# A change to a kernel

A Trainium2 kernel in Tile. Each change is traced through the code before it is run; then its result is given, and at the end why.

## The inputs

From the reference program:

~~~python
D_MODEL = 1024
BATCH = 1
SEQ = 256
DEPTH = 2
GRID_W = 64
MEM_LEN = 256
HEAD_DIM = 64
Q_BLOCK = 128
ROPE_THETA = 10000.0
LN_EPS = 1e-5
RMS_EPS = 1e-6
NA_HEADS = 4
NA_ROWS = 8
NA_COLS = 16
GQA_HEADS = 8
GQA_KV_HEADS = 2
GQA_GROUP = GQA_HEADS // GQA_KV_HEADS
MLA_HEADS = 4
MLA_Q_RANK = 256
MLA_KV_RANK = 128
MLA_NOPE = 64
MLA_ROPE = 32
MLA_V = 64
N_BRANCH = 3
A_WIDTH = NA_HEADS * HEAD_DIM
B_WIDTH = GQA_HEADS * HEAD_DIM
C_WIDTH = MLA_HEADS * MLA_V
IN_SPLITS = (A_WIDTH, A_WIDTH, A_WIDTH,
             B_WIDTH, GQA_KV_HEADS * HEAD_DIM, GQA_KV_HEADS * HEAD_DIM,
             MLA_Q_RANK, MLA_KV_RANK, MLA_ROPE,
             N_BRANCH * D_MODEL)
IN_COLS = sum(IN_SPLITS)
MEM_HEADS = 4
MEM_HEAD_DIM = D_MODEL // MEM_HEADS
D_FF = ((8 * D_MODEL // 3 + 127) // 128) * 128
N_EXPERTS = 8
TOP_K = 2
N_DENSE = (DEPTH + 1) // 2
N_MOE = DEPTH // 2
ALPHA = (2 * DEPTH) ** 0.25
BETA = (8 * DEPTH) ** -0.25
ATT_HEADS = D_MODEL // HEAD_DIM
MAX_REACH = 2048
def setup_inputs(seed=0):
    out = dict(first_inputs(seed))
    for name, value in second_inputs(seed + 1).items():
        if name != "x":
            out[name + "_2"] = value
    return out
def setup_inputs(seed=0):
    import zlib
    import numpy as np
    out = dict(_drawn_inputs(seed))
    spreads = {}
    factors = {'na_rpb': 2.83,
     'gqa_q_norm': 8.0,
     'gqa_k_norm': 8.0,
     'mla_q_norm': 4.377,
     'mla_kv_norm': 3.814,
     'ssm_a_re_2': 200.0,
     'ssm_glu_b_2': 8.0,
     'ssm_a_im_2': 30.76,
     'ssm_log_dt_2': 34.648,
     'ssm_b_re_2': 42.792,
     'ssm_b_im_2': 42.856,
     'ssm_c_re_2': 43.44,
     'ssm_c_im_2': 42.568}
    for name, (base, spread) in spreads.items():
        noise = np.random.default_rng([zlib.crc32(name.encode()), seed]).standard_normal(out[name].shape)
        drawn = base * np.exp(spread * noise) if base else spread * noise
        out[name] = jnp.asarray(drawn.astype(out[name].dtype))
    for name, factor in factors.items():
        out[name] = (out[name] * factor).astype(out[name].dtype)
    return out
~~~

## The kernel

This version passes the check below. Parts that the changes do not touch are left out, as marked.

~~~python
import math
from contextlib import ExitStack, contextmanager, nullcontext
import numpy as np
import concourse.bass as bass
import concourse.tile as tile
from concourse import mybir
from concourse.bass import ds, ts
F32 = mybir.dt.float32
F32R = mybir.dt.float32r
I32 = mybir.dt.int32
BF16 = mybir.dt.bfloat16
AF = mybir.ActivationFunctionType
ALU = mybir.AluOpType
AX = mybir.AxisListType
PSUM = bass.MemoryType.PSUM
P = 128
T = 256
D = 1024
DEPTH = 2
ALPHA = (2 * DEPTH) ** 0.25
LN_EPS = 1e-5
RMS_EPS = 1e-6
D_FF = 2816
NE = 8
NEG = -1e30
RAW, WHL, LNF = 6, 4, 2
QB = "naqk"
MSHARE, ESHARE = 0, 3
OSHARE = 0
PGA = False
# ... lines 31 to 44 stand in the diff
GXW = 1
GSAT = (4, 5)
SP = (4, 4, 4, 6)
SSMAT = (1, 2, 3, 4, 5, 6, 7)
SSMC = (1, 4)
XR, RR = 4, 2
ER, EX, EL, EY = 3, 1, 5, 24
EARLY = ([(0, i) for i in range(4, 9)] + [(ER, i) for i in range(5)] + [(EL, 0), (EL, 1)],
         [(EX, 16), (EX, 17), (0, EY)])
def AFF(nc):
    return nc.gpsimd
def ROTE(nc):
    return nc.vector
def SSE(nc):
    return nc.gpsimd
def NRM(nc):
    return nc.vector
HT = 128
C_LNG, C_LNB = 0, 56
C_MQ, C_MKV = 112, 116
C_PRE = 118
C_PSC = 134
C_D, C_GB = 150, 154
C_N = 158
class Cat:
    def __init__(self, *xs):
        self.at = [(x, k) for x in xs for k in range(x[0].shape[1])]
    def __getitem__(self, i):
        return _CatPart(self, i)
class _CatPart:
    def __init__(self, cat, i):
        self.cat, self.i = cat, i
    def __getitem__(self, key):
        x, k = self.cat.at[key[1]]
        return x[self.i][(key[0], k) + tuple(key[2:])]
class Net:
    def __init__(self, ctx, tc, I):
        self.tc, self.nc, self.I = tc, tc.nc, I
        nc = self.nc
        E = ctx.enter_context
        self.const = E(tc.tile_pool(name="const", bufs=1))
        self.rawpool, self.rawat = E(tc.tile_pool(name="raw", bufs=RAW)), dict(tag="raw")
        self.wh = E(tc.tile_pool(name="wh", bufs=WHL))
        self.wl = E(tc.tile_pool(name="wl", bufs=WHL))
        self.keep = E(tc.tile_pool(name="keep", bufs=1))
        self.act = None
        self.sm = E(tc.tile_pool(name="sm", bufs=2))
        self.pm = E(tc.tile_pool(name="pm", bufs=3, space=PSUM))
        self.pt = E(tc.tile_pool(name="pt", bufs=2, space=PSUM))
        self.ready = {}
        self.turn = self.share = self.spare = 0
        self.after = None
        self.step = None
        self.ring, self.ringat = None, -1
        self.cst = {}
        for n in ("ident", "pp"):
            t = self.const.tile(list(I[n].shape), F32, name=n)
            nc.sync.dma_start(t, I[n])
            self.cst[n] = t
        self.ident = self.cst["ident"]
        self.pp = self.cst["pp"]
    @contextmanager
    def phase(self, name):
        with self.tc.tile_pool(name=name, bufs=1, reuse_waits="tile") as p:
            old, self.act = self.act, p
            yield p
            self.act = old
    def mmps(self, name="ps", tag="ps"):
        return self.pm.tile([P, 512], F32, tag=tag, name=name, bufs={"ps": 3, "sc": 2, "pv": 1}[tag])
    def tps(self, name="tp"):
        return self.pt.tile([P, 512], F32, tag="tp", name=name)
    def bcast(self, row, n, tag, bufs=1):
        t = self.keep.tile([P, n], F32, tag=tag, name=tag, bufs=bufs)
        self.rowload(t, row)
        return t
    def rsqrt(self, out, var, n, eps, scale=1.0):
# ... lines 121 to 123 left out
        v.tensor_scalar(ve, var, scale, eps, op0=ALU.mult, op1=ALU.add)
# ... lines 125 to 127 left out
        for _ in range(3):
# ... lines 129 to 134 left out
    def fetch(self, src, name="w"):
        k, n = src.shape
        raw = None
# ... lines 138 to 140 left out
        if raw is None:
# ... lines 142 to 146 left out
    def wtile(self, src, name="w"):
# ... lines 148 to 150 left out
        raw = self.ready.pop((src.tensor.name, src.offset), None)
        if raw is None:
# ... lines 153 to 155 left out
        after = None
# ... lines 157 to 159 left out
        queue = self.tc.issue_after(after.ins) if after else nullcontext()
        H = self.wh.tile([P, kb, n], F32R, tag="wh", name=f"{name}_h")
        L = self.wl.tile([P, kb, n], F32R, tag="wl", name=f"{name}_l")
# ... lines 163 to 172 left out
    def split(self, src, H, L, scale=None):
        nc = self.nc
        if scale is None:
            ins = nc.scalar.copy(H, src)
            nc.vector.tensor_tensor(L, src, H.bitcast(F32), op=ALU.subtract)
        else:
            ins = nc.scalar.activation(H, src, AF.Copy, scale=scale)
            nc.vector.scalar_tensor_tensor(L, src, scale, H.bitcast(F32), op0=ALU.mult, op1=ALU.subtract)
        return ins
    def mm3(self, ps, sH, sL, mH, mL, first, last, skip=False):
        mm = self.nc.tensor.matmul
        mm(ps, sH, mH, start=first, stop=False, skip_group_check=skip)
        mm(ps, sL, mH, start=False, stop=False, skip_group_check=skip)
        mm(ps, sH, mL, start=False, stop=last, skip_group_check=skip)
    def xT(self, kb, tag, bufs=1):
# ... lines 188 to 190 left out
        H = pool.tile([P, kb, T], F32R, tag=tag + "h", name=tag + "h", bufs=bufs)
        L = pool.tile([P, kb, T], F32R, tag=tag + "l", name=tag + "l", bufs=bufs)
        return H, L
    def lin_tok(self, x, w, c0, n, evac, name="w", tag="ps", lag=False):
# ... lines 195 to 197 left out
        ps = [self.mmps(tag=tag) for _ in range(2)]
# ... lines 199 to 204 left out
        for a in steps:
            H, L = self.wtile(w[a * P:min(kb, a + 2) * P, c0:c0 + n], name)
            go(0, a, H, L)
            if a in tail:
                late.append((1, a, H, L))
# ... lines 210 to 226 left out
    def feat_mm(self, x, w, c0, outs, name="w", bank=False):
        n = len(outs) - 1
        kb = w.shape[0] // P
        for a in range(0, kb, 4):
            b = min(kb, a + 4)
            H, L = self.wtile(w[a * P:b * P, c0:c0 + P * len(outs)], name)
# ... lines 233 to 236 left out
    def transpose_to(self, src, x, k0, half, nblk, gcol=None, bcol=None, scale=None):
        nc = self.nc
        xH, xL = x
        for a in range(0, nblk, 4):
# ... lines 241 to 247 left out
            if gcol is None:
                self.split(src3, hh, ll, scale)
            elif bcol is None:
                for k in range(a, b):
                    self.evacuated = self.split(src3[:, k - a], hh[:, k - a], ll[:, k - a], gcol[:, k:k + 1])
            else:
                f = self.sm.tile([P, 4, P], F32, tag="lnf", name="lnf", bufs=LNF)
                for k in range(a, b):
                    g, o = gcol[:, k:k + 1], bcol[:, k:k + 1]
                    if k - a < 3:
                        self.evacuated = nc.scalar.activation(f[:, k - a], src3[:, k - a], AF.Identity, scale=g,
                                                              bias=o)
# ... lines 260 to 266 left out
    def ln_stats(self, r, st=None):
# ... lines 268 to 271 left out
        if st is None:
# ... lines 273 to 278 left out
    def ln_scale(self, r, rs, nb):
        self.nc.scalar.activation(r[:, :512], r[:, :512], AF.Identity, scale=rs, bias=nb)
        self.nc.vector.tensor_scalar(r[:, 512:], r[:, 512:], rs, nb, op0=ALU.mult, op1=ALU.add)
    def layer_norm(self, r, idx, half, x):
        _, rs, nb = self.ln_stats(r)
        self.ln_scale(r, rs, nb)
        self.transpose_to(r, x, 0, half, 8, self.pp[:, C_LNG + 8 * idx:], self.pp[:, C_LNB + 8 * idx:])
    def affine(self, rs, idx, hs):
        v = self.nc.vector
        for c in range(2):
            sl = ts(c, 512)
            g = self.bcast(self.I["lng"][idx, sl], 512, "lngt")
            b = self.bcast(self.I["lnb"][idx, sl], 512, "lnbt")
            for r, h in zip(rs, hs):
                AFF(self.nc).tensor_tensor(h[:, sl], r[:, sl], g, op=ALU.mult)
                AFF(self.nc).tensor_tensor(h[:, sl], h[:, sl], b, op=ALU.add)
    def rowload(self, t, row):
        src = bass.AP(tensor=row.tensor, offset=row.offset, ap=[[0, P], [1, t.shape[-1]]])
        self.nc.sync.dma_start(t, src)
    def rtile(self):
        return self.keep.tile([P, D], F32, tag="rt", name="rt", bufs=2)
# ... lines 300 to 323 left out
    def residual(self, x, w, idx):
        r = self.residual_sum(x, w)
        xo = self.xT(8, "x")
        for t in range(2):
            self.layer_norm(r[t], idx, t, xo)
        self.affine(r, idx, self.h)
        return xo
    def att_scores(self, q, k):
        ps = self.mmps("sc", "sc")
# ... lines 333 to 337 left out
    def att_probs(self, ps, scale, bias=None, pr=None):
        nc, v = self.nc, self.nc.vector
        if pr is None:
# ... lines 341 to 345 left out
        if bias is not None:
            for i in range(2):
                v.tensor_tensor_reduce(pr[:, i], src[:, i], bias[:, i], scale, -3e38, op0=ALU.add, op1=ALU.max,
                                       accum_out=mx[:, i:i + 1])
            src, scale = pr, 1.0
        else:
            v.tensor_reduce(mx, src, axis=AX.X, op=ALU.max)
        v.tensor_scalar(ng, mx, -scale, None, op0=ALU.mult)
        for i in range(2):
            nc.scalar.activation(pr[:, i], src[:, i], AF.Exp, scale=scale, bias=ng[:, i:i + 1],
# ... lines 356 to 360 left out
    def att_pT(self, pr, parts=None):
# ... lines 362 to 367 left out
        if parts:
            pT = [self.act.tile([P, 2, T], F32R, tag=n, name=n, bufs=4) for n in parts]
            self.split(tp, *pT)
# ... lines 371 to 375 left out
        ps = self.mmps("pv", "pv")
# ... lines 377 to 399 left out
    def hybrid(self, x, l):
        nc, v, act = self.nc, self.nc.vector, self.act
        I = self.I
# ... lines 403 to 423 left out
        for t in range(2):
# ... lines 425 to 428 left out
            nc.scalar.activation(sq, cz[:, :256], AF.Square, scale=1.0 / 16, accum_out=ss[:, 0:1])
            nc.scalar.activation(sq[:, :128], cz[:, 256:], AF.Square, scale=128 ** -0.5, accum_out=ss[:, 1:2])
# ... lines 431 to 433 left out
            self.transpose_to(cz, cx, 0, t, 2, gcol=self.pp[:, C_MQ + 2 * l:])
            self.transpose_to(cz[:, 256:], cx, 2, t, 1, gcol=self.pp[:, C_MKV + l:])
# ... lines 436 to 456 left out
            for src, dst in ((qc[t], qcT), (kc[t], kcT)):
                tp = self.tps()
                for h in range(4):
                    nc.tensor.transpose(tp[:96, ts(h, P)], src[:, h], self.ident)
                nc.scalar.copy(dst[:, :, ts(t, P)], tp[:96].rearrange("p (b q) -> p b q", q=P))
        self.lin_tok(x, w, 512, 512, ev(0, 512), name="wb")
        self.lin_tok(x, w, 1024, 512, ev(512, 512), name="wb")
        yT = self.xT(8, "x")
        def attend(pairs, y0, scale, bias=None):
            def finish(b, hs, pTs):
                o = self.att_pv([vv for _, _, vv in hs], pTs)
                self.split(o, yT[0][:, y0 + b], yT[1][:, y0 + b])
            for b, hs in enumerate(pairs):
                pTs = []
                for i, (q, k, _) in enumerate(hs):
                    pr = None
                    if bias is not None:
                        pr = act.tile([P, 2, T], F32, tag="pr", name="nab", bufs=4)
                        nc.sync.dma_start(pr, bias[2 * b + i].rearrange("(t q) k -> q t k", q=P))
                    pTs.append(self.att_pT(self.att_probs(self.att_scores([q], [k]), scale, pr, pr)))
                finish(b, hs, pTs)
        def hv(f, h):
            return [f[t][:, h * 64:h * 64 + 64] for t in range(2)]
        za = [z[t][:, 0:256] for t in range(2)]
        zv = [z[t][:, 896:1024] for t in range(2)]
        na = [[(qkT[64 * i:64 * i + 64, b], qkT[64 * i:64 * i + 64, 2 + b], hv(za, 2 * b + i)) for i in range(2)]
              for b in range(2)]
        attend(na, 0, 1.0, I["nab"][l])
        qb = act.tile([P, 4, T], F32, tag=QB, name="qb")
        kb = act.tile([P, T], F32, tag="kb", name="kb")
        for t in range(2):
            qk = z[t][:, 256:896].rearrange("p (h d) -> p h d", d=64)
            sq = act.tile([P, 10, 64], F32, tag="scrA", name="gsq")
            ss = self.sm.tile([P, 10], F32, tag="gss", name="gss")
            rr = self.sm.tile([P, 10], F32, tag="grr", name="grr")
            nc.scalar.activation(sq, qk, AF.Square)
            v.tensor_reduce(ss, sq, axis=AX.X, op=ALU.add)
            self.rsqrt(rr, ss, 10, RMS_EPS, 1.0 / 64)
            v.tensor_tensor(sq, qk, rr.unsqueeze(2).to_broadcast([P, 10, 64]), op=ALU.mult)
            v.tensor_tensor(sq[:, :8], sq[:, :8], gn[:, 0:1].to_broadcast([P, 8, 64]), op=ALU.mult)
            v.tensor_tensor(sq[:, 8:], sq[:, 8:], gn[:, 1:2].to_broadcast([P, 2, 64]), op=ALU.mult)
            qr = qk
            tmp = act.tile([P, 2, 10, 32], F32, tag="scrC", name="gtmp")
            self.rope(qr, sq, cosb[:, t], sinb[:, t], 32, tmp)
            tp = self.tps()
            for b in range(4):
                nc.tensor.transpose(tp[:, ts(b, P)], qr[:, 2 * b:2 * b + 2, :].rearrange("p h d -> p (h d)"), self.ident)
            nc.scalar.copy(qb[:, :, ts(t, P)], tp.rearrange("p (b q) -> p b q", q=P))
            tp = self.tps()
            nc.tensor.transpose(tp[:, :P], qr[:, 8:10, :].rearrange("p h d -> p (h d)"), self.ident)
            nc.scalar.copy(kb[:, ts(t, P)], tp[:, :P])
        def gq(h):
            r = slice(64 * (h // 4), 64 * (h // 4) + 64)
            return (qb[r, h % 4], kb[r], hv(zv, h // 4))
        ml = [[(qcT[:, 2 * b + i], kcT[:, 2 * b + i], [vc[t][:, 2 * b + i] for t in range(2)]) for i in range(2)]
              for b in range(2)]
        attend(ml, 6, 96 ** -0.5)
        attend([[gq(2 * b), gq(2 * b + 1)] for b in range(4)], 2, 0.125)
        gt, mg, mx = {}, [], []
        def gates(br, c):
            for t in range(2):
                gt[br, c, t] = act.tile([P, 512], F32, tag=f"gt{t}", name=f"gt{t}", bufs=3)
            self.lin_tok(x, w, 1952 + 1024 * br + 512 * c, 512,
                         lambda t, ps: nc.scalar.activation(gt[br, c, t], ps, AF.Tanh, scale=0.5), name="wg")
        def project(br, nm, k0, kn, c):
            def ev_p(t, ps):
                g, m = gt[br, c, t], mg[t][:, ts(c, 512)]
# ... lines 524 to 531 stand in the diff
        def more(n):
            for _ in range(n):
                if todo:
                    gates(*todo.pop(0))
        more(3)
        mg.extend((self.rtile(), self.rtile()))
        for br in BRO:
            nm, k0, kn = branches[br]
            if br == BRO[2]:
                mx = self.xT(8, "x")
            for c in range(2):
                project(br, nm, k0, kn, c)
                if br == BRO[2]:
                    for t in range(2):
                        self.transpose_to(mg[t][:, ts(c, 512)], mx, 4 * c, t, 4, scale=0.5)
                more(1)
        return mx
    def mem_x(self, tag):
        x = self.xT(8, tag)
        self.mem = self.act
        m = self.act.tile([P, 2, D], F32, tag="mraw", name="mraw")
        self.nc.sync.dma_start(m, self.I["mem"].rearrange("(t p) c -> p t c", p=P))
        for t in range(2):
            self.transpose_to(m[:, t], x, 0, t, 8)
        return x
    def memory_k(self, l, memx, part):
        if part == 0:
            self.km = [self.kvp.tile([P, 8, T], F32R, tag="km" + q, name="km" + q) for q in "hl"]
        k = self.km
        self.lin_feat(memx, self.I["mem_wkv"][l], 256 * part, 256,
                      lambda b, ps: self.split(ps, *(a[:, 2 * part + b] for a in k)), name="wmk")
    def memory_v(self, l, memx, c0, n):
        if c0 == 0:
            self.vm = [self.act.tile([P, 2, D], F32R, tag="vm" + q, name="vm" + q) for q in "hl"]
        vm = self.vm
        self.lin_tok(memx, self.I["mem_wkv"][l], D + c0, n,
                     lambda t, ps: self.split(ps, *(a[:, t, c0:c0 + n] for a in vm)), name="wmv")
    def fill(self, memx, l, items, spare=0):
        self.spare = spare
        for i in items:
            if isinstance(i, tuple):
                self.memory_v(l, memx, *i)
            else:
                self.memory_k(l, memx, i)
        self.spare = 0
    def memory_attention(self, x, l, memx):
        nc, act = self.nc, self.act
        I = self.I
        self.fill(memx, l, FILL[l][0], SP[0])
        q = [self.mem.tile([P, 8, T], F32R, tag="mraw", name="qmh"), act.tile([P, 8, T], F32R, tag="qml", name="qml")]
        self.lin_feat(x, I["mem_wq"][l], 0, D, lambda b, ps: self.split(ps, q[0][:, b], q[1][:, b]), name="wmq")
        yT = self.xT(8, "x")
        pTs = []
        for h in range(4):
            ps = self.mmps("sc", "sc")
            for t in range(2):
                for j in range(2):
                    b = 2 * h + j
                    self.mm3(ps[:, ts(t, T)], q[0][:, b, ts(t, P)], q[1][:, b, ts(t, P)], self.km[0][:, b],
                             self.km[1][:, b], j == 0, j == 1)
            pTs.append(self.att_pT(self.att_probs(ps, 1.0 / 16), ("pTh", "pTl")))
        self.fill(memx, l, FILL[l][1])
        for h in range(4):
            ps = self.mmps("pv", "pv")
            for j in range(2):
                for kb in range(2):
                    vs = [a[:, kb, h * 256 + j * P:h * 256 + j * P + P] for a in self.vm]
                    self.mm3(ps[:, ts(j, T)], *vs, pTs[h][0][:, kb], pTs[h][1][:, kb], kb == 0, kb == 1)
            self.split(ps.rearrange("p (j q) -> p j q", q=T), yT[0][:, 2 * h:2 * h + 2], yT[1][:, 2 * h:2 * h + 2])
        return yT
    def ffn(self, x, l):
# ... lines 603 to 605 left out
        for c in range(11):
# ... lines 607 to 609 left out
            for j, ps in enumerate(pss):
# ... lines 611 to 613 left out
                self.split(s, hid[0][:, 2 * c + j], hid[1][:, 2 * c + j])
        return self.residual(hid, self.I["ffn_w_down"][0], 3 + 3 * l)
    def moe_setup(self, idx):
# ... lines 617 to 624 left out
        rr = act.tile([P, 8, NE], F32, tag="rtr", name="rtr")
        nc.sync.dma_start(rr, self.I["moe_router"][0].rearrange("(k p) e -> p k e", p=P))
        self.rgb = act.tile([P, 8, 2, NE], F32, tag="rgb", name="rgb")
        for i, c in enumerate((C_LNG, C_LNB)):
            col = self.pp[:, c + 8 * idx:c + 8 * idx + 8].unsqueeze(2).to_broadcast([P, 8, NE])
            v.tensor_tensor(self.rgb[:, :, i], rr, col, op=ALU.mult)
        ps = self.mmps("rsum", "pv")
        for k in range(8):
            nc.tensor.matmul(ps[:, :2 * NE], self.cst["ones"], self.rgb[:, k].rearrange("p i e -> p (i e)"),
                             start=(k == 0), stop=(k == 7))
        self.rsum = act.tile([P, 2, NE], F32, tag="rsum", name="rsum")
        v.tensor_copy(self.rsum, ps[:, :2 * NE].rearrange("p (i e) -> p i e", e=NE))
    def prefetch(self, part):
        nc, act = self.nc, self.act
        if part == 0:
            hid = [act.tile([P, 22, P], F32, tag=t, name="early") for t in ("ehh", "ehl")]
            hid = [t.rearrange("p k t -> p (k t)") for t in hid]
            room = [t[:, 1024 * i:1024 * i + 1024] for t in hid for i in range(2)]
            room += [[t[:, 2048:2560] for t in hid]]
            t = self.rotp.tile([P, 4, 1024], F32, tag="rot", name="early")
            room += [t[:, i] for i in range(4)] + [self.rotp.tile([P, 1024], F32, tag="ssck", name="early")]
            room += [[self.keep.tile([P, 512], F32, tag=n, name="early") for n in ("lngt", "lnbt")]]
            room += [[self.sm.tile([P, 512], F32, tag="lnf", name="early", bufs=LNF) for _ in range(2)]]
        else:
            room = [act.tile([P, 1024], F32, tag=f"xg{q}", name="early", bufs=3) for q in "hl"]
            room += [[act.tile([P, 512], F32, tag=f"y{q}", name="early") for q in "hl"]]
        at = [(c + d, a) for c in range(0, 2560, 512) for d in (0, D_FF) for a in range(0, 8, 2)]
        for (e, i), t in zip(EARLY[part], room):
            c0, a = at[i]
            src = self.I["moe_w_gu"][0, e][a * P:(a + 2) * P, c0:c0 + 512]
            if isinstance(t, list):
                t = [u.unsqueeze(1) for u in t]
                for k in range(2):
                    nc.sync.dma_start(t[k][:, 0], src[k * P:k * P + P])
            else:
                t = t.rearrange("p (k c) -> p k c", k=2)
                nc.sync.dma_start(t, src.rearrange("(k p) c -> p k c", p=P))
            self.ready[src.tensor.name, src.offset] = t
    def logits(self, r, c):
        nc = self.nc
        if c == 0:
            self.lgps = [self.mmps("lg", "sc") for t in range(2)]
            self.rf = [self.act.tile([P, 8, P], F32, tag="xgh", name="rf", bufs=3) for t in range(2)]
        a = 4 * c
        for t in range(2):
            if c:
                self.stats.append(self.ln_stats(r[t])[1:])
            f = self.rf[t]
            tp = self.tps()
            for k in range(4):
                nc.tensor.transpose(tp[:, ts(k, P)], r[t][:, ts(a + k, P)], self.ident)
            nc.scalar.copy(f[:, a:a + 4], tp.rearrange("p (k q) -> p k q", q=P))
        for t in range(2 * c):
            for k in range(8):
                nc.tensor.matmul(self.lgps[t][:, :NE], self.rf[t][:, k], self.rgb[:, k, 0],
                                 start=(k == 0), stop=(k == 7))
    def route(self, r):
        nc, v, act = self.nc, self.nc.vector, self.act
        mm = nc.tensor.matmul
        sh = [P, 2, NE]
        def small(name, s=sh):
            return act.tile(s, F32, tag=name, name=name)
        lg = small("rlg")
        self.stats = []
        self.logits(r, 1)
        for t in range(2):
            rs, nb = self.stats[t]
# ... lines 692 to 698 stand in the diff
        v.tensor_tensor(cmp[:, :, :, 1], other, own, op=ALU.is_ge)
        c3 = cmp.rearrange("p t e i f -> p t (e i f)")
        v.tensor_tensor(c3, c3, self.cst["tri"].unsqueeze(1).to_broadcast([P, 2, 2 * NE * NE]), op=ALU.mult)
        rank = small("rrank")
        v.tensor_reduce(rank, cmp.rearrange("p t e i f -> p t e (i f)"), axis=AX.X, op=ALU.add)
        m16 = act.tile(sh, BF16, tag="rmask16", name="rmask16")
        v.tensor_scalar(m16, rank, 1.5, None, op0=ALU.is_lt)
        self.mask = small("rmask")
        self.anchor = v.tensor_scalar(self.mask, rank, 1.5, None, op0=ALU.is_lt)
        ps = self.mmps("pos", "pv")
        up, on = self.cst["upper16"], self.cst["ones16"]
        mm(ps[:, :16], up, m16.rearrange("p t e -> p (t e)"), start=True, stop=False)
        mm(ps[:, 8:16], on, m16[:, 0], start=False, stop=True)
        for t in range(2):
            mm(ps[:, 16:24], on, m16[:, t], start=(t == 0), stop=(t == 1))
        self.pos = small("rpos")
        v.tensor_copy(self.pos, ps[:, :16].rearrange("p (t e) -> p t e", e=NE))
        cm = small("rcm", [P, 1])
        v.tensor_reduce(cm, ps[:, 16:24], axis=AX.X, op=ALU.max)
        self.cmax = act.tile([P, 1], I32, tag="rcmi", name="rcmi")
        v.tensor_copy(self.cmax, cm)
        self.lg = lg
    def gates(self):
        nc, v, act = self.nc, self.nc.vector, self.act
        sh = [P, 2, NE]
        lg = self.lg
        mx = act.tile([P, 2], F32, tag="rmx", name="rmx")
        self.gate = act.tile(sh, F32, tag="rgate", name="rgate")
        v.tensor_reduce(mx, lg, axis=AX.X, op=ALU.max)
        v.tensor_tensor(self.gate, lg, mx.unsqueeze(2).to_broadcast(sh), op=ALU.subtract)
        nc.scalar.activation(self.gate, self.gate, AF.Exp)
        v.tensor_tensor(self.gate, self.gate, self.mask, op=ALU.mult)
        v.tensor_reduce(mx, self.gate, axis=AX.X, op=ALU.add)
        v.reciprocal(mx, mx)
        v.tensor_tensor(self.gate, self.gate, mx.unsqueeze(2).to_broadcast(sh), op=ALU.mult)
    def pick(self, pos, e0):
        pt = self.act.tile([P, 2, 2, P], F32R, tag="ptm", name="ptm", bufs=2)
        for i in range(2):
            for t in range(2):
                ins = self.nc.vector.tensor_scalar(
                    pt[:, t, i], self.cst["iota128"], pos[:, t, e0 + i:e0 + i + 1], self.mask[:, t, e0 + i:e0 + i + 1],
                    op0=ALU.is_equal, op1=ALU.mult)
        return pt, ins
    def experts(self, acc, base, pairs):
        nc, v, act = self.nc, self.nc.vector, self.act
        mm = nc.tensor.matmul
        pos = self.pos
        if base:
            pos = act.tile([P, 2, NE], F32, tag="rpos2", name="rpos2")
# ... lines 748 to 754 stand in the diff
            for f in range(8):
                ps = self.tps("xg")
                n = 0
                for t in range(2):
                    for q in range(2):
# ... lines 760 to 765 stand in the diff
                self.expert(e0 + i, xg[i], pt[:, :, i], acc, base + e0 + i == 0)
    def expert(self, e, xg, pt, acc, first):
        nc, v, act = self.nc, self.nc.vector, self.act
        mm = nc.tensor.matmul
        wgu, wd = self.I["moe_w_gu"][0, e], self.I["moe_w_down"][0, e]
        tp = self.tps("pT")
        ptf = pt.bitcast(F32)
        for t in range(2):
            nc.tensor.transpose(tp[:, ts(t, P)], ptf[:, t], self.ident)
        for t in range(2):
            mm(tp[:, 256:257], ptf[:, t], self.gate[:, t, e:e + 1], start=(t == 0), stop=(t == 1))
        ps_ = act.tile([P, 2, P], F32R, tag="pslot", name="pslot", bufs=2)
        nc.scalar.copy(ps_, tp[:, :256].rearrange("p (t s) -> p t s", s=P))
        gs = self.sm.tile([P, 1], F32, tag="gslot", name="gslot", bufs=2)
        v.tensor_copy(gs, tp[:, 256:257])
        hid = [act.tile([P, 22, P], F32R, tag=f"eh{q}", name=f"eh{q}") for q in "hl"]
        for c in range(6):
            n = min(512, D_FF - 512 * c)
            pa, pg = self.mmps("ea"), self.mmps("eg", "sc")
            for ps, c0 in ((pa, 512 * c), (pg, D_FF + 512 * c)):
                for a in range(0, 8, 2):
                    H, L = self.wtile(wgu[a * P:(a + 2) * P, c0:c0 + n], "we")
                    for k in range(2):
                        self.mm3(ps[:, :n], xg[0][:, a + k], xg[1][:, a + k], H[:, k], L[:, k],
                                 a + k == 0, a + k == 7)
            s = act.tile([P, 512], F32, tag="es", name="es", bufs=2)
            nc.scalar.activation(s[:, :n], pa[:, :n], AF.Silu)
            ins = v.tensor_tensor(s[:, :n], s[:, :n], pg[:, :n], op=ALU.mult)
            if c == 4:
                self.last = ins
            if self.step and e in SSMAT and c in SSMC:
                self.step(ins)
            tp = self.tps("eT")
            nb = n // P
            for k in range(nb):
                nc.tensor.transpose(tp[:, ts(k, P)], s[:, ts(k, P)], self.ident)
            self.split(tp[:, :n].rearrange("p (k t) -> p k t", t=P), hid[0][:, 4 * c:4 * c + nb],
                       hid[1][:, 4 * c:4 * c + nb])
        py = [self.mmps("ey"), self.mmps("ey", "sc")]
        for c in range(2):
            for a in range(0, 22, 2):
                H, L = self.wtile(wd[a * P:(a + 2) * P, ts(c, 512)], "wd")
                for k in range(a, a + 2):
                    self.mm3(py[c], hid[0][:, k], hid[1][:, k], H[:, k - a], L[:, k - a], k == 0, k == 21)
            yh = act.tile([P, 512], F32R, tag="yh", name="yh")
            yl = act.tile([P, 512], F32R, tag="yl", name="yl")
            self.split(py[c], yh, yl, gs)
            for t in range(2):
                o = self.mmps("eo", "ps" if t and e == NE - 1 and c and EO else "pv")
                mm(o, ps_[:, t], yh, start=True, stop=False)
                mm(o, ps_[:, t], yl, start=False, stop=True)
                a = acc[t][:, ts(c, 512)]
                if first:
                    v.scalar_tensor_tensor(a, a, ALPHA, o, op0=ALU.mult, op1=ALU.add)
                else:
                    v.tensor_tensor(a, a, o, op=ALU.add)
# ... lines 822 to 833 stand in the diff
        self.prefetch(1)
        hs = [self.keep.tile([P, 2, D], F32R, tag="x" + q, name="hs" + q, bufs=2) for q in "hl"]
        self.hs = [[a[:, t] for t in range(2)] for a in hs]
# ... lines 837 to 860 stand in the diff
        own = [lambda: None] * RAW
        self.ring = own + [lambda t=t: t for t in more[:XR]]
        self.ring += [lambda: self.rtile().rearrange("p (k c) -> p k c", c=512)] * RR
        self.share = MSHARE
        self.spare, self.after = SPARE, last
        steps = between()
        self.step = lambda ins: self.behind(ins, steps)
        self.experts(acc, 0, range(0, NE, 2))
        for _ in steps:
            pass
        self.share, self.step, self.after, self.ring = 0, None, None, None
        self.accst = [act.tile([P, 2, 6], F32, name=f"accst{t}") for t in range(2)]
        for t in range(2):
            self.ln_sums(acc[t], self.accst[t])
        ahead = {}
        for w, c0, a in after[:RAW]:
            src = w[a * P:(a + 2) * P, c0:c0 + 512]
            ahead[src.tensor.name, src.offset] = self.fetch(src, "we")
        n = nc.values_load(self.cmax[0:1, 0:1], min_val=0, max_val=T)
        with self.tc.If(n > P):
            main = self.rawpool, self.rawat
            self.rawpool, self.rawat = self.keep, dict(tag="rt", bufs=2)
            self.experts(acc, P, range(0, NE, 2))
            for t in range(2):
                self.ln_sums(acc[t], self.accst[t])
            self.rawpool, self.rawat = main
        self.ready.update(ahead)
    def behind(self, ins, steps):
        with self.tc.issue_after(ins.ins):
            next(steps, None)
    def moe_norm(self, idx, l):
        nc, v, act = self.nc, self.nc.vector, self.act
        g, b = (act.tile([P, D], F32, tag=f"xg{q}", name=f"xg{q}", bufs=3) for q in "hl")
        self.rowload(g, self.I["lng"][idx])
        self.rowload(b, self.I["lnb"][idx])
        gp = act.tile([P, 2, 8], F32, tag="gpre", name="gpre")
        for i, c in enumerate((C_LNG, C_LNB)):
            v.tensor_tensor(gp[:, i], self.pp[:, c + 8 * idx:c + 8 * idx + 8],
                            self.pp[:, C_PRE + 8 * l:C_PRE + 8 * l + 8], op=ALU.mult)
        x = self.xT(8, "x")
        for t in range(2):
            _, rs, nb = self.ln_stats(self.h[t], self.accst[t])
            for c in range(2):
                if MD:
                    v.tensor_scalar(self.h[t][:, ts(c, 512)], self.h[t][:, ts(c, 512)], rs, nb, op0=ALU.mult,
                                    op1=ALU.add)
            if not MD:
                self.ln_scale(self.h[t], rs, nb)
            self.transpose_to(self.h[t], x, 0, t, 8, gp[:, 0], gp[:, 1])
        for t in range(2):
            nc.gpsimd.tensor_tensor(self.h[t], self.h[t], g, op=ALU.mult)
            nc.gpsimd.tensor_tensor(self.h[t], self.h[t], b, op=ALU.add)
        return x
    def rms_scale(self, tmp, after):
        nc, v, act = self.nc, self.nc.vector, self.act
        one = act.tile([P, P], F32, tag=tmp[0], name="rone", bufs=tmp[1])
        nc.gpsimd.memset(one, 1.0)
        ss = self.sm.tile([P, 2], F32, tag="pn_s", name="pn_s")
        rs = act.tile([P, 2], F32, name="pn_r")
        for t in range(2):
            with self.tc.issue_after(after.ins):
                nc.scalar.activation(self.rtile(), self.h[t], AF.Square, accum_out=ss[:, t:t + 1])
        self.rsqrt(rs, ss, 2, RMS_EPS, 1.0 / D)
        ps = self.tps("row")
        for t in range(2):
            dg = act.tile([P, P], F32, tag=tmp[0], name="rdg", bufs=tmp[1])
# ... lines 927 to 931 left out
    def post_norm(self, x, w, l, out=None):
# ... lines 933 to 936 left out
        def ev(c):
            def f(t, ps):
# ... lines 939 to 946 left out
                for d in range(2):
                    sl = ts(d, 512)
                    v.scalar_tensor_tensor(self.h[t][:, sl], y[t][:, sl], rs, self.h[t][:, sl],
                                           op0=ALU.mult, op1=ALU.add)
                    if out is not None:
                        nc.sync.dma_start(out[ts(t, P), sl], self.h[t][:, sl])
            return f
        self.lin_tok_pair(x, w, ev)
    def pre_norm(self, l):
        x = self.xT(8, "x")
        for t in range(2):
            self.transpose_to(self.h[t], x, 0, t, 8, self.pp[:, C_PRE + 8 * l:])
# ... lines 959 to 982 left out
    def ssm_prepare(self):
        nc, v, act = self.nc, self.nc.vector, self.act
        I = self.I
        S = [P, 16]
        rot = self.rotp
        def small(name):
            return (rot if name == "ss_r" else act).tile(S, F32, tag=name, name=name)
# ... lines 990 to 996 left out
        dt, xr, th = small("ss_dt"), small("ss_x"), small("ss_th")
# ... lines 998 to 1002 left out
        self.decay = small("ss_r")
        v.scalar_tensor_tensor(self.decay, q, 1.0, s, op0=ALU.add, op1=ALU.mult)
        em = small("ss_em")
# ... lines 1006 to 1013 left out
        k, tr = small("ss_k"), small("ss_tr")
# ... lines 1015 to 1019 left out
        ph, pl = small("ss_ph"), small("ss_pl")
# ... lines 1021 to 1027 left out
        hf, h2, sn, cs = small("ss_hf"), small("ss_h2"), small("ss_sn"), small("ss_cs")
# ... lines 1029 to 1035 left out
        re, im, ct, t1 = small("ss_re"), small("ss_im"), small("ss_ct"), small("ss_t1")
# ... lines 1037 to 1042 left out
        nr, kr, ki = small("ss_nr"), small("ss_kr"), small("ss_ki")
# ... lines 1044 to 1056 left out
        for p0 in range(0, 16, 8):
# ... lines 1058 to 1062 left out
            t5 = act.tile(B, F32, tag="ssct", name="ssct")
# ... lines 1064 to 1076 left out
        for q4 in range(0, 16, 2):
# ... lines 1078 to 1081 left out
            f = act.tile(B, F32, tag="ssc0", name="ssf")
            g = act.tile(B, F32, tag="ssc1", name="ssg")
# ... lines 1084 to 1090 left out
            for j, off in ((1, 0.0), (0, 0.25)):
# ... lines 1092 to 1096 left out
                nc.scalar.activation(self.rot[:, j, q4:q4 + 2], g, AF.Sin, scale=2 * math.pi)
        self.nsin = rot.tile([P, 16], F32, name="nsin")
        v.tensor_scalar(self.nsin, self.rot[:, 1, :, HT], -1.0, None, op0=ALU.mult)
    def ssm(self, u):
# ... lines 1101 to 1105 left out
        for po in range(4):
            del zs[:]
            for pq in range(4):
# ... lines 1109 to 1143 left out
                zs.append(m1)
# ... lines 1145 to 1152 left out
            v.scalar_tensor_tensor(y, y, self.pp[:, C_D + po:C_D + po + 1], ps[:, :T], op0=ALU.mult, op1=ALU.add)
# ... lines 1154 to 1157 left out
            nc.scalar.activation(t2, t2, AF.Tanh, scale=math.sqrt(2 / math.pi))
            v.scalar_tensor_tensor(y, t2, 1.0, y, op0=ALU.add, op1=ALU.mult)
            yield
    def silu2(self, dst, ps, row):
        s = self.sm.tile([P, T], F32, tag="sil", name="sil", bufs=2)
        (self.nc.gpsimd if PSIL else self.nc.vector).tensor_tensor(dst, ps, row, op=ALU.mult)
        self.nc.scalar.activation(s, dst, AF.Tanh, scale=0.5)
        self.nc.vector.scalar_tensor_tensor(dst, s, 1.0, dst, op0=ALU.add, op1=ALU.mult)
    def causal_probs(self, pr, q, k, scale, bias):
        nc, v = self.nc, self.nc.vector
        ps = self.mmps("sc", "sc")
# ... lines 1169 to 1173 left out
        for i, c in enumerate(cols):
            v.tensor_tensor_reduce(pr[:, c], ps[:, c], bias[:, c], scale, -3e38, op0=ALU.add, op1=ALU.max,
                                   accum_out=mx[:, i:i + 1])
        v.tensor_scalar(ng, mx, -1.0, None, op0=ALU.mult)
        for i, a in enumerate(parts):
            nc.scalar.activation(a, a, AF.Exp, bias=ng[:, i:i + 1], accum_out=sm[:, i:i + 1])
        v.reciprocal(sm, sm)
        for i, a in enumerate(parts):
            nc.scalar.activation(a, a, AF.Copy, scale=sm[:, i:i + 1])
# ... lines 1183 to 1191 left out
        ps = self.mmps("pv", "pv")
# ... lines 1193 to 1198 left out
    def even(self, x):
        nc, v, act = self.nc, self.nc.vector, self.act
        I = self.I
# ... lines 1202 to 1205 left out
        bias = act.tile([P, 3 * P], F32, name="dil_bias")
        nc.sync.dma_start(bias, I["dil_bias"])
# ... lines 1208 to 1213 left out
        def scaled(dst):
            return lambda t, ps: nc.scalar.activation(dst(t), ps, AF.Copy, scale=rs[:, t:t + 1])
# ... lines 1216 to 1232 left out
        def attend(b):
            pr = self.rtile()
            pTs = [self.causal_pT(self.causal_probs(pr[:, 512 * i:512 * i + 3 * P],
                                                    *(a[64 * i:64 * i + 64, b] for a in qkT), 0.125, bias))
# ... lines 1237 to 1243 left out
            self.split(m, mx[0][:, b], mx[1][:, b], 0.5)
        self.share, self.spare = ESHARE, 4
        with self.phase("ssm"):
# ... lines 1247 to 1249 left out
            def step(n):
                for _ in range(n):
# ... lines 1252 to 1273 left out
        with self.phase("glu"):
            smx = self.xT(4, "smx")
            gx = self.xT(4, "sgx")
            for b in range(0, 4, GXW):
                self.split(y[:, b:b + GXW], gx[0][:, b:b + GXW], gx[1][:, b:b + GXW], 0.5)
            hb = self.sm.tile([P, 4], F32, tag="ghb", name="ghb", bufs=1)
            v.tensor_scalar(hb, self.pp[:, C_GB:C_GB + 4], 0.5, None, op0=ALU.mult)
            def glu(b, ps):
                s = self.sm.tile([P, T], F32, tag="sil", name="sil", bufs=2)
                nc.scalar.activation(s, ps, AF.Tanh, scale=0.5, bias=hb[:, b:b + 1])
                v.scalar_tensor_tensor(s, s, 1.0, y[:, b], op0=ALU.add, op1=ALU.mult)
                v.tensor_tensor(s, s, gs[:, b], op=ALU.mult)
                self.split(s, smx[0][:, b], smx[1][:, b], 0.125)
# ... lines 1287 to 1291 left out
    def odd(self, x, out):
        nc, v, act = self.nc, self.nc.vector, self.act
        I = self.I
# ... lines 1295 to 1302 left out
        def pool(b, ps):
# ... lines 1304 to 1318 left out
            self.split(m, mixed[0][:, b], mixed[1][:, b])
# ... lines 1320 to 1323 left out
        for g in range(4):
            def ev(b, ps, g=g):
                b = 4 * g + b
                s = self.sm.tile([P, T], F32, tag="sil", name="sil", bufs=2)
                v.scalar_tensor_tensor(s, ps, self.pp[:, C_PSC + b:C_PSC + b + 1], gs[:, b],
                                       op0=ALU.mult, op1=ALU.mult)
                self.split(s, yx[0][:, b], yx[1][:, b], 0.5)
# ... lines 1331 to 1334 left out
        I = self.I
# ... lines 1336 to 1368 left out
def layout(inputs):
    f = np.float32
    a = {n: np.ascontiguousarray(v) for n, v in inputs.items()}
    I = {n: a[n] for n in (
        "w_in", "gqa_q_norm", "gqa_k_norm", "mla_w_uq", "mla_w_ukv", "w_proj_a", "w_proj_b", "w_proj_c", "w_out",
        "mem_wq", "mem_wkv", "mem_wo", "ffn_w_gu", "ffn_w_down", "moe_router", "moe_w_gu", "moe_w_down",
        "post_norm_2", "even_w_in_2", "even_w_out_2", "ssm_glu_w_2", "odd_w_in_2", "pool_w_2", "odd_w_out_2")}
# ... lines 1376 to 1381 left out
    lng = np.concatenate([a["emb_ln_g"][None], a["ln_g"].reshape(6, D)])
    lnb = np.concatenate([a["emb_ln_b"][None], a["ln_b"].reshape(6, D)])
    I["lng"], I["lnb"] = lng, lnb
    I["pp"] = np.ascontiguousarray(np.concatenate([cols(v) for v in (
        lng, lnb, a["mla_q_norm"], a["mla_kv_norm"], a["pre_norm_2"], a["pool_scale_2"], a["ssm_d_2"],
# ... lines 1387 to 1418 left out
    mult = (dl <= 128).astype(int) + (dl % 4 == 0) + (dl % 16 == 0)
    mult = np.where(dl >= 0, mult, 0)
# ... lines 1421 to 1428 left out
    e = np.arange(NE)
    tri = np.stack([e[None, :] > e[:, None], e[None, :] < e[:, None]], axis=1).astype(f)
    I["tri"] = np.broadcast_to(tri.reshape(-1), (P, 2 * NE * NE)).copy()
# ... lines 1432 to 1439 left out
    arrays, I = {}, {}
    for n, v in layout(inputs).items():
        arrays[f"in_{n}_dram"] = v
        I[n] = nc.dram_tensor(f"in_{n}_dram", v.shape, mybir.dt.from_np(v.dtype), kind="ExternalInput").ap()
# ... lines 1444 to 1448 left out
~~~

## The check

Each version is built for the chip and then run in the instruction-level simulator with its race detector on. The run must end, and the outputs must be finite and agree with the reference within bounds. A version can fail by a data race, a semaphore race, a deadlock, NaN or inf, wrong values, a read of memory that it has not written, or a refusal by the build. The simulator fills memory that was never written with NaN and refuses most reads of bytes that still belong to an earlier tile. Tile gives a tile its slot at its first write; tiles of one tag take their slots in the order in which the code first writes them, while other ready work may be reordered; a deadlock over slots is found when the kernel is built. The race detector takes semaphore waits and drains, with what follows from them, as order. Queue order serves between TensorE's matmuls and transposes, except in the row-tile case below; on another engine it does not order a compute instruction's write after an earlier compute instruction's read, whatever the distance. It also counts as data races, when nothing orders them, two engines on one PSUM bank and 32-partition quadrant, reads included; two matmuls from different row tiles of one tiling mode into one bank and quadrant; and two Pool instructions in which different Q7 cores both read or both write the same 16 partitions, the cores being counted from each operand's start partition. A wait on an engine's compute instruction covers its earlier compute instructions. Most reads of SBUF or PSUM bytes last written under another tensor's name are refused, padding included.

## Change 1, to the kernel above

~~~diff
--- before.py
+++ after.py
@@ -31,14 +31,11 @@
 PSIL = False
 ESTEP = (2, 2, 2, 1, 6)
 OPOOL = (1, 4)
-SPARE = 4
+SPARE = 0
 BRO = (0, 1, 2)
 SPW = 4
-ADDP = (1,)
 PQ1 = False
 EO, MD = True, True
-HC = 1
-MO = True
 V0, V1, V2, V3 = (0, 512), (512, 512), (512, 256), (768, 256)
 START = (0, 1, 2, 3)
 FILL = (((V0, V2), (V3,)), ((V0, V2), (V3,)), ((0, 1), (2, 3)))
@@ -524,8 +521,8 @@
                 if br == BRO[0]:
                     v.scalar_tensor_tensor(m, g, 1.0, ps, op0=ALU.add, op1=ALU.mult)
                 else:
-                    v.scalar_tensor_tensor(g, g, 1.0, ps, op0=ALU.add, op1=ALU.mult)
-                    (nc.gpsimd if br in ADDP else v).tensor_tensor(m, m, g, op=ALU.add)
+                    v.scalar_tensor_tensor(ps, g, 1.0, ps, op0=ALU.add, op1=ALU.mult)
+                    v.tensor_tensor(m, m, ps, op=ALU.add)
             self.lin_tok((yT[0][:, k0:k0 + kn], yT[1][:, k0:k0 + kn]), I[nm][l], 512 * c, 512, ev_p, name="wp")
         branches = (("w_proj_a", 0, 2), ("w_proj_b", 2, 4), ("w_proj_c", 6, 2))
         todo = [(br, c) for br in BRO for c in range(2)]
@@ -692,7 +689,8 @@
             c = self.sm.tile([P, NE], F32, tag="rlc", name="rlc")
             v.scalar_tensor_tensor(c, self.rsum[:, 0], nb, self.rsum[:, 1], op0=ALU.mult, op1=ALU.add)
             v.scalar_tensor_tensor(lg[:, t], self.lgps[t][:, :NE], rs, c, op0=ALU.mult, op1=ALU.add)
-        cmp = act.tile([P, 2, NE, 2, NE], F32, tag="ssct", name="rcmp")
+        cmp, _ = (act.tile([P, 512], F32, tag="es", name="rcmp", bufs=2) for i in range(2))
+        cmp = cmp[:, :4 * NE * NE].rearrange("p (t e i f) -> p t e i f", t=2, e=NE, i=2)
         s4 = [P, 2, NE, NE]
         other, own = lg.unsqueeze(2).to_broadcast(s4), lg.unsqueeze(3).to_broadcast(s4)
         v.tensor_tensor(cmp[:, :, :, 0], other, own, op=ALU.is_gt)
@@ -748,7 +746,7 @@
             v.tensor_scalar(pos, self.pos, -float(base), None, op0=ALU.add)
         for e0 in pairs:
             if self.slots is None:
-                with self.tc.issue_after(self.last.ins) if MO and e0 else nullcontext():
+                with self.tc.issue_after(self.last.ins) if e0 else nullcontext():
                     self.slots = self.pick(pos, e0)
             pt, self.slots = self.slots[0], None
             xg = [[act.tile([P, 8, P], F32R, tag=f"xg{q}", name=f"xg{q}", bufs=3) for q in "hl"] for i in range(2)]
@@ -760,6 +758,8 @@
                         mm(ps[:, :2 * P], self.hs[q][t][:, ts(f, P)], pt[:, t].rearrange("p i s -> p (i s)"),
                            start=(n == 0), stop=(n == 3))
                         n += 1
+                o = ps[:, :2 * P]
+                nc.scalar.activation(o, o, AF.Identity, scale=self.gcol[:, f:f + 1], bias=self.bcol[:, f:f + 1])
                 for i in range(2):
                     self.split(ps[:, ts(i, P)], xg[i][0][:, f], xg[i][1][:, f])
             for i in range(2):
@@ -822,12 +822,7 @@
     def moe(self, x, w, idx, between, after):
         nc, v, act = self.nc, self.nc.vector, self.act
         self.moe_setup(idx)
-        gb = []
-        for c in range(2):
-            for n, tag in (("lng", ("es", "yh")[c]), ("lnb", ("es", "yl")[c])):
-                t = act.tile([P, 512], F32, tag=tag, name=n, bufs=2 - c)
-                gb.append(t)
-                self.rowload(t, self.I[n][idx, ts(c, 512)])
+        self.gcol, self.bcol = self.pp[:, C_LNG + 8 * idx:], self.pp[:, C_LNB + 8 * idx:]
         r = self.residual_sum(x, w, lambda r: self.logits(r, 0))
         self.prefetch(0)
         self.route(r)
@@ -837,24 +832,20 @@
         acc = self.h
         for t in range(2):
             self.ln_scale(r[t], *self.stats[t])
-        self.slots = self.pick(self.pos, 0)
-        for t in range(2):
             for c in range(2):
                 sl = ts(c, 512)
-                h = self.h[t][:, sl]
-                behind = self.anchor if t + c == 0 or not MO else self.slots[1]
-                with self.tc.issue_after(behind.ins):
-                    eng = v if t and c == HC else nc.gpsimd
-                    eng.tensor_tensor(h, r[t][:, sl], gb[2 * c], op=ALU.mult)
-                    ins = eng.tensor_tensor(h, h, gb[2 * c + 1], op=ALU.add)
-                    if eng is nc.gpsimd:
-                        last = ins
-                    self.split(h, self.hs[0][t][:, sl], self.hs[1][t][:, sl])
-        if MO:
-            self.gates()
-        else:
-            with self.tc.issue_after(self.anchor.ins):
-                self.gates()
+                self.split(r[t][:, sl], self.hs[0][t][:, sl], self.hs[1][t][:, sl])
+        self.slots = self.pick(self.pos, 0)
+        self.gates()
+        for c in range(2):
+            gb = []
+            for n, tag in (("lng", ("es", "yh")[c]), ("lnb", ("es", "yl")[c])):
+                gb.append(act.tile([P, 512], F32, tag=tag, name=n, bufs=2 - c))
+                self.rowload(gb[-1], self.I[n][idx, ts(c, 512)])
+            for t in range(2):
+                h = self.h[t][:, ts(c, 512)]
+                nc.gpsimd.tensor_tensor(h, r[t][:, ts(c, 512)], gb[0], op=ALU.mult)
+                last = nc.gpsimd.tensor_tensor(h, h, gb[1], op=ALU.add)
         more = [t[:, 4 * i:4 * i + 4].rearrange("p (k a) t -> p k (a t)", a=2)
                 for t in (self.keep.tile([P, 8, T], F32, tag="x" + q, name="more", bufs=2) for q in "hl")
                 for i in range(2)]
~~~

### Trace

**Step 1, hunks.**
- Constants: `SPARE` goes 4 to 0; `ADDP`, `HC` and `MO` go.
- `project`: the gated product is written back into PSUM `ps`; the sum into `m` is always on VectorE.
- `route`: `cmp` moves from tag "ssct" to "es" (2 slots, [P,512]); a second "es" tile `_` is created.
- `experts`: the `MO` test goes; a ScalarE activation scales and shifts `ps[:, :256]` in place, from `self.gcol`, `self.bcol`.
- `moe`, start: the four `gb` row loads (tags es, es, yh, yl) leave; column slices of `pp` replace them.
- `moe`, middle: `hs` is now the split of normalised `r`. `pick` and `gates` follow, then `gb` is loaded (es, es, then yh, yl) and Pool forms `h`.

**Step 2, project.** `v.scalar_tensor_tensor(ps, g, 1.0, ps, ...)` has one PSUM input (`ps`), one SBUF input (`g`) and an fp32 PSUM output. The Trainium skill's PSUM page allows VectorE one PSUM tensor input and 4-byte writes. `tensor_tensor(m, m, ps)` also has a single PSUM input. The value is the old one: m + (g+1)·ps. In-place elementwise use reads each element before writing it, and fp32 with a PSUM operand cannot enter a two-port mode. Both instructions name the tile, so Tile orders them. Sound.

**Step 3, cmp.** 4·8·8 = 256 columns of 512; with t=2, e=8, i=2 the remaining f is 8, so the shape is the old [P,2,8,2,8]. Both i planes are written (`is_gt`, `is_ge`) before the product with `tri` and the reduction. `_` is never written, so under the stated rule it claims no slot. The readers of `cmp` end with `rank`, and nothing before `rank` waits on a later "es" tile. Closed.

**Step 4, is the affine right after the gather?** The matmul has `self.hs[q][t][:, ts(f, P)]` stationary, tokens on partitions, so output partition p is feature 128f+p. `gcol[:, f:f+1]` is `pp[:, C_LNG+8*idx+f]`, the column `layer_norm` uses for block f. A filled slot gets g·x+b, as before. An empty slot gets b instead of 0; its gate `gs` is 0 and its column of `pt` is 0, so its contribution vanishes and stays finite. The fp32 PSUM write by ScalarE is legal. Both following splits read the same tile, so they come after it. Values agree.

**Step 5, hs and h.** `ln_scale(r[t], ...)` normalises all 1024 columns, then two splits per t write the whole of `hs`. Nothing changes `r` afterwards; Pool computes `h = r*gb[0] + gb[1]` over both halves and both t. Pool touches SBUF only. `self.gates()` still follows `self.mask`. The arithmetic is unchanged.

**Step 6, slots of yh and yl.** Before, the c=1 rows were loaded into yh and yl ahead of `self.prefetch(1)`. What holds them now? `prefetch(1)` has

`room += [[act.tile([P, 512], F32, tag=f"y{q}", name="early") for q in "hl"]]`

and `EARLY[1]` is `[(EX, 16), (EX, 17), (0, EY)]`. The room list is two xg tiles, then the y pair, so the third entry (0, 24) goes into yh and yl by DMA. `self.prefetch(1)` remains above the hunk, and the row loads come below it:

`gb.append(act.tile([P, 512], F32, tag=tag, name=n, bufs=2 - c))`

For c=1 the tags are yh and yl with bufs=1. Each has one slot, and "early" was first written earlier in the code, so lng[512:] and lnb[512:] wait until "early" is released.

**Step 7, when is "early" released?** `at` runs c in steps of 512, two d, four a: 8 entries per c. Index 24 is c=1536, d=0, a=0: expert 0's gate/up weight at the chunk `c == 3`, first piece. It is consumed by `wtile` inside `self.experts(acc, 0, ...)`, through `self.ready.pop(...)`. So the row load for c=1 must follow the split of expert 0's piece 24. That alone is no cycle: the work up to there reads `xg` and weights, not `h`.

**Step 8, does piece 24 need the late Pool work?** Expert 0's pieces 0 to 23 precede it, and H/L tiles of "wh" and "wl" (WHL = 4) are first written in code order. Pieces 4 to 8 are early, so 19 must be fetched: 0–3 and 9–23. The ring is

`own` (6), `more[:XR]` (4), then `[lambda: self.rtile()...] * RR` (2).

Taken in order, fetches 1–6 are pieces 0–3, 9, 10; fetches 7–10 are 11–14; fetches 11 and 12, pieces 15 and 16, take `rtile()`, tag "rt", bufs=2. Where does `r` live? `residual_sum` is left out. A [P,1024] sum distinct from `self.h`, in a kernel whose such buffers come from `rtile`, suggests "rt", though the line is unseen. Then piece 15's DMA needs `r[0]` or `r[1]` released, and the last readers of both include Pool's c=1 multiply by `gb[0]` in yh.

The chain closes: row load into yh → release of "early" → split of piece 24 → pieces 15, 16 in order → an "rt" slot → release of `r` → Pool's c=1 multiply → the row load. Swapping ready work cannot open it, since every link is data or slot.

**Step 9, a second link.** `self.spare, self.after = SPARE, last`, and `last` is Pool's final c=1 add. `wtile` has `queue = self.tc.issue_after(after.ins) if after else nullcontext()`. A split queued this way before piece 24 would be held behind `last`, again behind yl; with `SPARE` at 0 it is open whether any is. The choosing lines 157 to 159 are left out, so step 8 does not rest on this.

**Step 10, the other half.** For c=0 the rows use the two "es" slots, one held by `cmp` until `rank`; Pool's c=0 work frees them before expert 0's `s` tiles. No cycle there. xg takes 3 slots, unchanged. Bytes barely move, so no space sum is needed. The `If` block uses `gcol` and `bcol` from resident `pp`.

**Step 11, weighing.** The arithmetic, PSUM operands and `cmp` bytes hold. The fault is in slot order: the c=1 gain and bias rows now stand behind a prefetched weight in single-slot tags, whose only consumer stands behind the release of `r`, which needs those rows. The forecast is a deadlock over slots found when the kernel is built, with the unseen home of `r` and the ring's use as the remaining doubt.

Verdict before the run: it deadlocks (chance of passing: 10 in 100).

### Result

The version deadlocked.

~~~text
DeadlockException: Deadlock detected!
Tile lngt_26883 (needed by I-26884, InstDMACopy from kernel.py::294) is waiting for a slot of tag 'lngt' (without tag= or offset=, a tile's tag is its name) of pool 'keep' (bufs=1); all of that tag's slots are held by early_8597.
Tile lnbt_26885 (needed by I-26886, InstDMACopy from kernel.py::294) is waiting for a slot of tag 'lnbt' (without tag= or offset=, a tile's tag is its name) of pool 'keep' (bufs=1); all of that tag's slots are held by early_8598.
Tile lng_8757 (needed by I-8758, InstDMACopy from kernel.py::294) is waiting for a slot of tag 'yh' of pool 'moe' (bufs=1); all of that tag's slots are held by early_8715.
Tile lnb_8759 (needed by I-8760, InstDMACopy from kernel.py::294) is waiting for a slot of tag 'yl' of pool 'moe' (bufs=1); all of that tag's slots are held by early_8716.
Tile rt_9044 (needed by I-9045, InstDMACopy from kernel.py::142) is waiting for a slot of tag 'rt' (without tag= or offset=, a tile's tag is its name) of pool 'keep' (bufs=2); all of that tag's slots are held by rt_8423, rt_8424.
Tile ssc0_13055 (needed by I-13058, InstDMACopy from kernel.py::1056) is waiting for a slot of tag 'ssc0' (without tag= or offset=, a tile's tag is its name) of pool 'moe' (bufs=1); all of that tag's slots are held by ssc0_12346.
Tile ssc1_13056 (needed by I-13059, InstDMACopy from kernel.py::1056) is waiting for a slot of tag 'ssc1' (without tag= or offset=, a tile's tag is its name) of pool 'moe' (bufs=1); all of that tag's slots are held by ssc1_12347.
Tile we_r_9244 (needed by I-9245, InstDMACopy from kernel.py::142) is waiting for a slot of tag 'raw' of pool 'raw' (bufs=6); all of that tag's slots are held by we_r_9080, we_r_9092, we_r_9104, we_r_9116, we_r_9128, we_r_9140.
If the tiles on a line above must be live at the same time, raise bufs= for their tag or give some of them another tag.
  line 1436, in kernel: with tile.TileContext(nc, schedule_with_timeline_sim=True) as tc:
~~~

## Trying a fix

Steps 6 to 8 found it: lng_8757 and lnb_8759 wait for the single "yh" and "yl" slots held by early_8715 and early_8716, while rt_9044 waits on rt_8423 and rt_8424, likely `r`. The rows must be first written before `self.prefetch(1)` fills those tags.

~~~diff
--- before.py
+++ after.py
@@ -827,5 +827,4 @@
         self.prefetch(0)
         self.route(r)
-        self.prefetch(1)
         hs = [self.keep.tile([P, 2, D], F32R, tag="x" + q, name="hs" + q, bufs=2) for q in "hl"]
         self.hs = [[a[:, t] for t in range(2)] for a in hs]
@@ -847,4 +846,5 @@
                 nc.gpsimd.tensor_tensor(h, r[t][:, ts(c, 512)], gb[0], op=ALU.mult)
                 last = nc.gpsimd.tensor_tensor(h, h, gb[1], op=ALU.add)
+        self.prefetch(1)
         more = [t[:, 4 * i:4 * i + 4].rearrange("p (k a) t -> p k (a t)", a=2)
                 for t in (self.keep.tile([P, 8, T], F32, tag="x" + q, name="more", bufs=2) for q in "hl")
~~~

The c=1 rows now claim "yh" and "yl" first, and Pool can finish with only `r` and those rows. Piece 24 then takes the slots before `self.experts` reads it from `ready`. The rows in "es" wait only for `cmp`, which ends at `rank`. No tile grows or is added, so the space total stands. The remaining risk is the left-out ring and `wtile` lines with SPARE at 0, or a race that the deadlock hid; both seem small. Chance of passing: 85 in 100.

The patched version passed the check.

The run confirms the repair for the check, though not on a chip. It does not itself show where `r` lives: the lines that decide this, and those that use the ring, are left out. "only `r` and those rows" is false: Pool also reads the "es" rows. Nor must both of those "wait only for `cmp`", which holds one of two slots. The patch cures the fault. Piece 24's load now waits for Pool's last reads of the c=1 rows. Moving only the c=1 row loads above `self.prefetch(1)` would give the same order in "yh" and "yl", but it was not tried.

## Why change 1 failed

The deciding rule comes from the check's statement: tiles of one tag are first written in code order, and a slot must be released before its next tile takes it. In the kernel before the change the four row loads stood before `self.prefetch(1)`, so the "early" pair in "yh" and "yl" waited for the c=1 affine (Pool, and VectorE for t = 1), not the reverse.

On a chip. The build stops while the instructions are being ordered, so no program exists and nothing reaches a chip.

The trace in hindsight. Steps 6 to 8 decided it, and their counts hold. Step 8 guessed that `r` lives in "rt" and that the ring is taken in order, both on left-out lines. The message supports the first; piece 15 itself is likely, not named.

Step 9 rested on lines 157 to 159. Its link to `last`, if `SPARE = 0` leaves one at all, closes no cycle in the patched version, since `last` no longer waits on "early".

To carry over. When a load is moved below a prefetch whose tiles can hold all the slots of its tag, trace what releases a prefetched tile, and check whether that release waits, through data, order or other slots, on the consumer of the moved load.
